# A change to a kernel

A Trainium2 kernel in Tile. Each change is traced through the code before it is run; then its result is given, and at the end why.

## The inputs

From the reference program:

~~~python
D_MODEL = 1024
BATCH = 1
SEQ = 256
DEPTH = 1
D_MIX = 1024
FOX_HEADS = 6
FOX_HEAD_DIM = 64
FOX_WIDTH = FOX_HEADS * FOX_HEAD_DIM
Q_BLOCK = 128
GLA_HEADS = 4
GLA_DV = 96
GLA_DK = 48
GLA_KWIDTH = GLA_HEADS * GLA_DK
GLA_VWIDTH = GLA_HEADS * GLA_DV
GLA_GATE_RANK = 16
GLA_GATE_TAU = 16.0
GLA_CHUNK = 64
POOL_WINDOWS = (2, 4, 8, 16)
POOL_GROUP = 64
POOL_WIDTH = len(POOL_WINDOWS) * POOL_GROUP
IN_SPLITS = (FOX_WIDTH, FOX_WIDTH, FOX_WIDTH, FOX_HEADS,
             GLA_KWIDTH, GLA_KWIDTH, GLA_VWIDTH, GLA_VWIDTH, GLA_GATE_RANK,
             POOL_WIDTH)
IN_OFFSETS = tuple(int(o) for o in np.cumsum(IN_SPLITS)[:-1])
N_IN = sum(IN_SPLITS)
FORGET_OFFSET = 3 * FOX_WIDTH
N_EXPERTS = 32
TOP_K = 4
D_EXPERT = 1024
SWIGLU_ALPHA = 1.702
SWIGLU_LIMIT = 7.0
MOE_BLOCK = 256
N_MOD = 6
LN_EPS = 1e-5
RMS_EPS = 1e-6
DEEPNORM_ALPHA = (2 * DEPTH) ** 0.25
DEEPNORM_BETA = (8 * DEPTH) ** -0.25
kernel_name = 'hybrid_fox_gla_pool_moe_deepnorm'
~~~

The reference program's inputs, by name, type and shape:

~~~text
x: float32 [1, 256, 1024]
c: float32 [1, 1024]
w_ada: float32 [1, 1024, 6144]
b_ada: float32 [1, 6144]
w_in: float32 [1, 1024, 2582]
b_in: float32 [1, 2582]
gla_w_a2: float32 [1, 16, 192]
gla_b_a: float32 [1, 192]
gla_norm_g: float32 [1, 384]
pool_w: float32 [1, 4, 64, 64]
pool_scale: float32 [1, 256]
w_out: float32 [1, 1024, 1024]
ln1_g: float32 [1, 1024]
ln1_b: float32 [1, 1024]
w_router: float32 [1, 1024, 32]
b_router: float32 [1, 32]
w_gate_up: float32 [1, 32, 1024, 2048]
b_gate_up: float32 [1, 32, 2048]
w_down: float32 [1, 32, 1024, 1024]
b_down: float32 [1, 32, 1024]
ln2_g: float32 [1, 1024]
ln2_b: float32 [1, 1024]
~~~

## The kernel

This version passes the check below. Parts that the changes do not touch are left out, as marked.

~~~python
from contextlib import ExitStack
import numpy as np
import concourse.bass as bass
import concourse.tile as tile
from concourse import mybir
from concourse._compat import with_exitstack
F32 = mybir.dt.float32
BF16 = mybir.dt.bfloat16
I32 = mybir.dt.int32
U32 = mybir.dt.uint32
AF = mybir.ActivationFunctionType
OP = mybir.AluOpType
AX = mybir.AxisListType
PSUM = bass.MemoryType.PSUM
P = 128
D = 1024
KT = D // P
S = 256
TT = S // P
NE = 32
TOPK = 4
# ... lines 22 to 29 stand in the diff
RANK = 16
TAU = 16.0
CH = 64
WINS = (2, 4, 8, 16)
PG = 64
# ... lines 35 to 37 left out
LN_EPS = 1e-5
RMS_EPS = 1e-6
NEG = -1e30
# ... lines 41 to 49 stand in the diff
R_ZB, R_BA, R_NG, R_G1, R_G2, R_L1G, R_L1B, R_L2G, R_L2B, R_END = 0, 4, 5, 6, 8, 10, 12, 14, 16, 18
def shape_constants():
    k = np.zeros((P, K_END), np.float32)
    i = np.arange(P)
    a, b = i[:, None], i[None, :]
    same = (a // CH) == (b // CH)
    k[:, K_ID:K_ID + P] = a == b
    k[:, K_TRIC:K_TRIC + P] = same & (a <= b)
    k[:, K_AFTC:K_AFTC + P] = same & (a > b)
    k[:, K_TRII:K_TRII + P] = a <= b
    k[:, K_TRII + P:K_TRII + 2 * P] = 1.0
    k[:, K_TRIS:K_TRIS + P] = a < b
    k[:, K_MASK + P:K_MASK + 2 * P] = np.where(b <= a, 0.0, NEG)
    k[:, K_IOTA:K_IOTA + CAP] = 1.0 + np.arange(CAP)
    k[:, K_E32:K_E32 + NE] = np.arange(NE)
    k[:, K_E4:K_E4 + P] = i[:, None] % 32 == 0
    k[:, K_I4:K_I4 + NE] = i[:, None] % 32 == np.arange(NE)
    s = np.arange(S)
    for w, win in enumerate(WINS):
        band = ((s[None, :] - a >= 0) & (s[None, :] - a < win)) / np.minimum(s + 1, win)[None, :]
        band = band - (s[None, :] == a)
        late = ((b - a >= 0) & (b - a < win)) / float(win) - (a == b)
# ... lines 72 to 81 stand in the diff
    rings = [ctx.enter_context(tc.tile_pool(name="ring", bufs=NA))]
    turn = [0]
    def ring_tile(name):
        i = 0
        if len(rings) > 1:
            i = int(turn[0] % (NA + NB) >= NA)
            turn[0] += 1
# ... lines 89 to 101 stand in the diff
    trii = kc[:, K_TRII:K_TRII + 2 * P]
    ones = kc[:, K_TRII + P:K_TRII + 2 * P]
    iota1 = kc[:, K_IOTA:K_IOTA + CAP]
# ... lines 105 to 111 stand in the diff
    gat = const.tile([P, TT, NE], F32, name="gat")
# ... lines 113 to 130 stand in the diff
        t = pool.tile([P, 8], F32, tag="rsq", name=name)
        V.tensor_scalar(t[:, :n], var, scale, eps, op0=OP.mult, op1=OP.add)
        G.tensor_tensor(o, t[:, :n], half[:, :n], op=OP.pow)
# ... lines 134 to 139 left out
    with tc.tile_pool(name="early", bufs=1) as ea, tc.tile_pool(name="late", bufs=1, side="right") as la_, \
            tc.tile_pool(name="pps", bufs=8, space=PSUM) as pps:
        def bank(name):
            return pps.tile([P, 512], F32, tag="b", name=name)
        ada, wz1 = [], []
        def load_ada1(cc):
            t = ring_tile(f"ada1_{cc}").rearrange("p (k s n) -> p k s n", k=KT, s=2)
            for h in range(2):
                SY.dma_start(t[:, :, h], w_ada[0, :, h * D + cc * 256:h * D + (cc + 1) * 256]
                             .rearrange("(k p) n -> p k n", p=P))
            ada.append(t.rearrange("p k s n -> p k (s n)"))
# ... lines 151 to 189 stand in the diff
                t = ring_tile(f"{nm}_{i}").rearrange("p (k n) -> p k n", n=D)
                SY.dma_start(t, w_ada[0, i * 512:(i + 1) * 512, j * D:(j + 1) * D].rearrange("(k p) n -> p k n", p=P))
# ... lines 192 to 210 stand in the diff
        V.tensor_mul(cond, cond, colv[:, 56:64])
        hT = la_.tile([P, KT, S], F32, tag="hT", name="hT")
        for q in range(4):
            b = bank(f"xT{q}").rearrange("p (k s) -> p k s", k=2)
            for kk in range(2):
# ... lines 216 to 221 left out
        zb = ea.tile([P, ZN + GKW + GVW], F32, name="zb")
        for r, c0, n in ((R_ZB, 0, 512), (R_ZB + 1, 512, 512), (R_ZB + 2, 1024, 512), (R_ZB + 3, 1536, ZN - 1536),
                         (R_BA, ZN, GKW), (R_NG, ZN + GKW, GVW)):
            b = bank(f"zb{r}")
            add_row(b[:, :n], r, n, True)
            A.copy(zb[:, c0:c0 + n], b[:, :n])
# ... lines 228 to 234 stand in the diff
                for k in range(KT):
                    g = slice(32 * (k // 2), 32 * (k // 2) + 32)
                    mm(b[g], cond[:, k:k + 1].to_broadcast([P, 32]), ada[cc][:, k], k % 2 == 0, k % 2 == 1)
                A.copy(part, b)
# ... lines 239 to 243 left out
            for q in range(4):
                mm(b[:, q // 2, q % 2], part[:, q * P:(q + 1) * P], kc[:, K_E4:K_E4 + P] if cc == 0 else ones, True, True)
            V.tensor_add(m1[:, :, 2 * cc:2 * cc + 2], b[:, :, :, 0],
                         colv[:, 0:16].rearrange("p (s k) -> p s k", s=2)[:, :, 2 * cc:2 * cc + 2])
            k = 2 * cc
# ... lines 249 to 275 stand in the diff
        G.memset(kz, 0.0)
        for m in range(6):
            for h2 in range(2):
                r = slice(64 * h2, 64 * h2 + 64)
                bias = colv[r, 48 + m:49 + m]
                src = pqk[m // 2][r, m % 2]
# ... lines 282 to 297 left out
        neg = ea.tile([P, TT, FH + GKW], F32, tag="tmp", name="neg")
        V.tensor_scalar(neg, lin, 0.0, None, op0=OP.min)
        V.scalar_tensor_tensor(lab, neg, 2.0, lin, op0=OP.mult, op1=OP.subtract)
        A.activation(lab, lab, AF.Exp)
        A.activation(lab, lab, AF.Ln, bias=1.0)
        V.tensor_sub(lab, neg, lab)
        ls = lab[:, :, 0:FH]
        la = lin[:, :, FH:]
# ... lines 306 to 313 left out
        for h in range(FH):
            r = 64 * (1 - h % 2)
            SY.dma_start(kz[r:r + 1, h], FT[h:h + 1])
        b = bank("pFq")
        mm(b[:, 0:FH], trii[:, :P], ls[:, 0], True, True)
        mm(b[:, FH:2 * FH], ones, ls[:, 0], True, False)
# ... lines 320 to 343 stand in the diff
        for a in range(2):
            b = bank(f"pq{a}")
            for j in range(2):
                r = slice(64 * j, 64 * j + 64)
                mm(b[r, :S], pw[r, a], pm[r, a], True, True)
            V.tensor_scalar(oT[:, 6 + a], b[:, :S], colv[:, 54 + a:55 + a], None, op0=OP.mult)
        ss = [ea.tile([P, FH, P], F32, tag="s0", name="sc0"), ea.tile([P, FH, S], F32, tag="s1", name="sc1")]
        for t in range(TT):
            n = (t + 1) * P
            s = ss[t]
            for h in range(FH):
                b = bank(f"ps{t}_{h}")
                mm(b[:, :n], qz[:, h, t * P:(t + 1) * P], kz[:, h, :n], True, True)
                V.scalar_tensor_tensor(s[:, h], b[:, :n], Fq[:, t * FH + h:t * FH + h + 1],
                                       kc[:, K_MASK + S - n:K_MASK + S], op0=OP.add, op1=OP.add)
            mx = ea.tile([P, FH], F32, tag="mx", name=f"mx{t}")
            V.tensor_reduce(mx, s, axis=AX.X, op=OP.max, negate=True)
            sm = ea.tile([P, FH], F32, tag="sm", name=f"sm{t}")
            for h in range(FH):
# ... lines 363 to 368 stand in the diff
                h = 2 * m + h2
                b = bank(f"ppT{h}")
                T.transpose(b[:, 0:P], ss[0][:, h], ident)
                for k in range(2):
                    T.transpose(b[:, (1 + k) * P:(2 + k) * P], ss[1][:, h, k * P:(k + 1) * P], ident)
                pT = ea.tile([P, 384], F32, tag=f"pT{h2}", name=f"pT{h}")
                A.copy(pT, b[:, :384])
                r = slice(64 * h2, 64 * h2 + 64)
                hd = slice(h * FD, (h + 1) * FD)
# ... lines 378 to 425 stand in the diff
            for n in range(3):
                t, r0 = n // 2, (n % 2) * CH
                b = bank(f"kv{a}{n}")
                mm(b[:, :192], kout[r0:r0 + CH, t, 2 * a:2 * a + 2, :].rearrange("p h d -> p (h d)"),
# ... lines 430 to 437 left out
        for t in range(TT):
            b = bank(f"at{t}").rearrange("p (h n) -> p h n", h=GH)
            at = la_.tile([P, GH, P], F32, tag=("eb", "kin")[t], name=f"at{t}")
# ... lines 441 to 455 left out
            ms = la_.tile([P, GH], F32, tag="ms", name=f"ms{t}")
            V.tensor_reduce(ms, sq.rearrange("p (h d) -> p h d", h=GH), axis=AX.X, op=OP.add)
            rs = la_.tile([P, GH], F32, tag="rsg", name=f"rsg{t}")
            rsqrt(rs, ms, 1.0 / GV, RMS_EPS, GH, la_, f"rtg{t}")
# ... lines 460 to 482 stand in the diff
            part = la_.tile([P, 512], F32, tag="part", name=f"row{j}")
            A.copy(part, b)
            b = bank(f"pcol{j}").rearrange("p (q m) -> p q m", q=4)
            for q in range(4):
                T.transpose(b[:, q], part[:, q * P:(q + 1) * P], ident)
            V.tensor_add(m2[:, j].rearrange("p (n q) -> p n q", n=2), b[:, :, 0:P:64].rearrange("p q n -> p n q"),
                         colv[:, 24 + 8 * j:32 + 8 * j].rearrange("p (n q) -> p n q", n=2))
        V.tensor_mul(hA, m2[:, 1], colv[:, 64:72])
        V.tensor_mul(hB, m2[:, 1], colv[:, 72:80])
        V.tensor_add(hB, hB, m2[:, 0])
# ... lines 493 to 499 stand in the diff
            for j in range(3):
                T.transpose(b[:, j], o_gla[:, t, j * P:(j + 1) * P], ident)
            A.copy(oT[:, 3:6, t * P:(t + 1) * P], b[:, 0:3])
        h2T = la_.tile([P, KT, S], F32, tag="hT", name="h2T")
        lgp = la_.tile([P, S], F32, name="lgp")
        lg = la_.tile([P, TT, NE], F32, name="lg")
        top = la_.tile([P, TT, 8], F32, name="top")
        tix = la_.tile([P, TT, 8], U32, name="tix")
        txf = la_.tile([P, TT, 8], F32, name="txf")
        ntop = la_.tile([P, TT], F32, name="ntop")
# ... lines 510 to 515 stand in the diff
                for k in (3, 4, 5):
                    mm(py[t][n], oT[:, k, t * P:(t + 1) * P], wo[k // 4][:, k % 4, n * 512:(n + 1) * 512], False, k == 5)
                y = xs[:, t, n * 512:(n + 1) * 512]
                V.scalar_tensor_tensor(y, y, ALPHA, py[t][n], op0=OP.mult, op1=OP.add)
# ... lines 520 to 525 left out
            for q in range(2):
# ... lines 527 to 530 left out
                for j in range(4):
                    k = 4 * q + j
                    o = h2T[:, k, t * P:(t + 1) * P]
                    if j % 2:
                        A.activation(o, b[:, j], AF.Identity, bias=hB[:, k:k + 1], scale=hA[:, k:k + 1])
                    else:
                        V.tensor_scalar(o, b[:, j], hA[:, k:k + 1], hB[:, k:k + 1], op0=OP.mult, op1=OP.add)
            b = bank(f"plg{t}")
# ... lines 539 to 577 stand in the diff
    wk = ctx.enter_context(tc.tile_pool(name="wk", bufs=2, side="right", reuse_waits="tile"))
    one = ctx.enter_context(tc.tile_pool(name="one", bufs=1, side="right", reuse_waits="tile"))
    g2p = one.tile([P, D], F32, name="g2p")
    bgu = one.tile([P, 512], F32, name="bgu")
    bdn = one.tile([NE, D], F32, tag="row", name="bdn")
# ... lines 583 to 603 left out
    def load_next():
        kind, e, f, a = jobs[done[0]]
        loaded.setdefault((kind, e), []).extend(f(*a))
        done[0] += 1
    def weights(kind, e):
        while len(loaded.get((kind, e), ())) < KT:
            load_next()
# ... lines 611 to 639 stand in the diff
            for kind in range(2):
                w = None if k == KT else up(k, kind)
                for hf in range(2):
                    o = gu[hf * 64:(hf + 1) * 64, kind]
# ... lines 644 to 653 left out
        A.activation(s, g, AF.Sigmoid, scale=SW_ALPHA)
        V.scalar_tensor_tensor(l, l, 1.0, g, op0=OP.add, op1=OP.mult)
        V.tensor_mul(l, l, s)
        return l
    def down(act, m, dn, yb, nm):
# ... lines 659 to 664 left out
        for f in range(KT):
            w = dn(f)
            for n in range(2):
                mm(b[n * 64:(n + 1) * 64], aT[:, f % 4, (f // 4) * 64:(f // 4) * 64 + 64],
                   w[:, n * 512:(n + 1) * 512], f == 0, f == KT - 1)
# ... lines 670 to 679 stand in the diff
            with tc.For_i(0, NE, 1) as e:
                n_e = nc.values_load(cnti[0:1, bass.ds(e, 1)], min_val=0, max_val=S)
                for pair in range(2):
                    with tc.If(n_e > CAP * (1 + 2 * pair)):
                        nm = f"x{pair}"
                        pc2 = one.tile([P, TT, 2], F32, tag="pc2", name=f"pc2{nm}")
                        gc2 = one.tile([P, TT, 2], F32, tag="gc2", name=f"gc2{nm}")
                        oh4 = one.tile([P, 4], F32, tag="oh4", name=f"oh4{nm}")
                        V.tensor_copy(oh4, ident[:, bass.ds(e * 4, 4)])
                        for m in range(2):
# ... lines 690 to 696 stand in the diff
                                t = one.tile([P, D], F32, tag="row", name=f"xu{nm}{m}_{k}_{kind}")
                                SY.dma_start(t, w_gate_up[0, bass.ds(e, 1), k * P:(k + 1) * P, kind * DE:(kind + 1) * DE]
                                             .rearrange("o k n -> (o k) n"))
                                return t
                            def dn(f):
                                t = one.tile([P, D], F32, tag="row", name=f"xd{nm}{m}_{f}")
                                SY.dma_start(t, w_down[0, bass.ds(e, 1), f * P:(f + 1) * P, :]
                                             .rearrange("o k n -> (o k) n"))
# ... lines 705 to 711 stand in the diff
        V.tensor_scalar(acc, w[0], cond[:, 0:1], None, op0=OP.mult)
        for k in range(1, KT):
            V.scalar_tensor_tensor(acc, w[k], cond[:, k:k + 1], acc, op0=OP.mult, op1=OP.add)
        for n in range(2):
            b = mps.tile([P, 512], F32, tag="m", name=f"pg2{n}")
            mm(b, ones, acc[:, n * 512:(n + 1) * 512], True, False)
            add_row(b, R_G2 + n, 512, False)
            V.tensor_scalar(g2p[:, n * 512:(n + 1) * 512], b, 1.0, None, op0=OP.add)
    def first_norm_rows():
        for i, r in enumerate((R_L1G, R_L1B)):
            for n in range(2):
                b = mps.tile([P, 512], F32, tag="m", name=f"pl{i}{n}")
                add_row(b, r + n, 512, True)
                for t in range(TT):
                    o, x1 = ax1[:, t, n * 512:(n + 1) * 512], n1[:, t, n * 512:(n + 1) * 512]
                    if i == 0:
                        V.scalar_tensor_tensor(o, x1, ALPHA, b, op0=OP.mult, op1=OP.mult)
                    else:
                        V.scalar_tensor_tensor(o, b, ALPHA, o, op0=OP.mult, op1=OP.add)
    def last_norm_rows():
        r = [wk.tile([P, D], F32, tag="yb", name="lnw0"), one.tile([P, D], F32, tag="row", name="lnw1")]
        for i, r0 in enumerate((R_L2G, R_L2B)):
            for n in range(2):
                b = mps.tile([P, 512], F32, tag="m", name=f"pln{i}{n}")
                add_row(b, r0 + n, 512, True)
                A.copy(r[i][:, n * 512:(n + 1) * 512], b)
        return r
    NP = NE // 2
    def slots(i):
        return dispatch(posm[:, :, 2 * i:2 * i + 2], gat[:, :, 2 * i:2 * i + 2], str(i))
    disp = {0: slots(0)}
    prev = None
    for i in range(NP):
# ... lines 745 to 778 stand in the diff
        V.tensor_add(r, r, ax1[:, t])
        st6 = one.tile([P, 2, 6], F32, tag=f"st{t}", name=f"st6{t}")
        for n in range(2):
            V.bn_stats(st6[:, n], r[:, n * 512:(n + 1) * 512])
        mu, rs = layer_norm_stats(st6, one, f"b{t}")
        V.tensor_scalar(r, r, mu, rs, op0=OP.subtract, op1=OP.mult)
# ... lines 785 to 805 stand in the diff
    r = run_bass_kernel_spmd(nc, [arrays], core_ids=[0])
    return r.results[0]["out_0"]
~~~

## The check

Each version is built for the chip and then run in the instruction-level simulator with its race detector on. The run must end, and the outputs must be finite and agree with the reference within bounds. A version can fail by a data race, a semaphore race, a deadlock, NaN or inf, wrong values, a read of memory that it has not written, or a refusal by the build. The simulator fills memory that was never written with NaN and refuses most reads of bytes that still belong to an earlier tile. Tile gives a tile its slot at its first write; tiles of one tag take their slots in the order in which the code first writes them, while other ready work may be reordered; a deadlock over slots is found when the kernel is built.

## Change 1, to the kernel above

~~~diff
--- before.py
+++ after.py
@@ -22,8 +22,8 @@
 DE = 1024
 CAP = 64
 NA, NB = 5, 3
-PAIR_MORE, PAIR_G2 = 2, 1
-PAIR_MORE, PAIR_G2 = 2, 1
+PAIR_MORE, PAIR_G2 = 6, 5
+PAIR_MORE, PAIR_G2 = 6, 5
 FH, FD = 6, 64
 GH, GK, GV = 4, 48, 96
 GKW, GVW = GH * GK, GH * GV
@@ -41,9 +41,8 @@
 C_FQ, C_FK, C_FV, C_FF = 0, 384, 768, 1152
 C_GQ, C_GK, C_GV, C_GR, C_GA, C_PU = 1158, 1350, 1542, 1926, 2310, 2326
 N_IN = 2582
-O_FV, O_FF, O_GQ, O_GK, O_GA, O_PU, O_GV, O_GR, ZN = 0, 384, 390, 582, 774, 790, 1046, 1430, 1814
-Z1 = 1024
-PU1 = Z1 - O_PU
+O_FF, O_GQ, O_GK, O_GA, O_PU, O_FV, O_GV, O_GR, ZN = 0, 6, 198, 390, 406, 662, 1046, 1430, 1814
+Z1, FV1 = 1024, 362
 K_ID, K_TRIC, K_AFTC, K_TRII, K_TRIS, K_MASK, K_IOTA = 0, 128, 256, 384, 640, 768, 1024
 K_E32, K_E4, K_I4, K_BAND = 1088, 1120, 1248, 1280
 K_END = K_BAND + 4 * 384
@@ -72,10 +71,17 @@
         k[:, K_BAND + w * 384:K_BAND + w * 384 + S] = band
         k[:, K_BAND + w * 384 + S:K_BAND + (w + 1) * 384] = late
     return k
+def packed_columns(c, b_ada, b_in, pool_scale, ln1_g, ln1_b, b_router):
+    v = [b_ada[0], b_in[0, :C_FV], pool_scale[0], c[0], ln1_g[0], ln1_b[0], np.pad(b_router[0], (0, P - NE))]
+    return np.ascontiguousarray(np.concatenate(v).reshape(-1, P).T)
+def packed_rows(b_ada, b_in, gla_b_a, gla_norm_g, ln1_g, ln1_b, ln2_g, ln2_b):
+    b = b_in[0]
+    v = [np.concatenate([b[C_FF:C_GV], b[C_GA:], b[C_FV:C_FF], b[C_GV:C_GA]]), gla_b_a[0], gla_norm_g[0], b_ada[0, 2 * D:3 * D],
+         b_ada[0, 5 * D:], ln1_g[0], ln1_b[0], ln2_g[0], ln2_b[0]]
+    return np.ascontiguousarray(np.concatenate([np.pad(a, (0, -len(a) % 512)) for a in v]).reshape(R_END, 512))
 @with_exitstack
-def block_kernel(ctx: ExitStack, tc, x, c, w_ada, b_ada, w_in, b_in, gla_w_a2, gla_b_a, gla_norm_g,
-                 pool_w, pool_scale, w_out, ln1_g, ln1_b, w_router, b_router, w_gate_up, b_gate_up,
-                 w_down, b_down, ln2_g, ln2_b, consts, out):
+def block_kernel(ctx: ExitStack, tc, x, w_ada, w_in, gla_w_a2, pool_w, w_out, w_router, w_gate_up, b_gate_up,
+                 w_down, b_down, cols, rows, consts, out):
     nc = tc.nc
     V, A, G, T, SY = nc.vector, nc.scalar, nc.gpsimd, nc.tensor, nc.sync
     const = ctx.enter_context(tc.tile_pool(name="const", bufs=1))
@@ -89,13 +95,8 @@
         return rings[i].tile([P, 4096], F32, tag="w", name=name)
     def mm(o, l, r, start, stop, **kw):
         T.matmul(o, l, r, start=start, stop=stop, skip_group_check=True, **kw)
-    stg = const.tile([80, P], F32, name="stg")
-    A.dma_start(stg[56:64], c.rearrange("o (a p) -> (o a) p", p=P))
-    A.dma_start(stg[0:48], b_ada.rearrange("o (a p) -> (o a) p", p=P))
-    A.dma_start(stg[48:54], b_in[:, 0:C_FV].rearrange("o (a p) -> (o a) p", p=P))
-    A.dma_start(stg[54:56], pool_scale.rearrange("o (a p) -> (o a) p", p=P))
-    A.dma_start(stg[64:72], ln1_g.rearrange("o (a p) -> (o a) p", p=P))
-    A.dma_start(stg[72:80], ln1_b.rearrange("o (a p) -> (o a) p", p=P))
+    colv = const.tile([P, 81], F32, name="colv")
+    A.dma_start(colv, cols)
     kc = const.tile([P, K_BAND], F32, name="kc")
     A.dma_start(kc, consts[:, 0:K_BAND])
     ident = kc[:, K_ID:K_ID + P]
@@ -105,7 +106,6 @@
     n1 = const.tile([P, TT, D], F32, name="n1")
     xs = n1
     ax1 = const.tile([P, TT, D], F32, name="ax1")
-    colv = const.tile([P, 80], F32, name="colv")
     hA = const.tile([P, KT], F32, name="hA")
     hB = const.tile([P, KT], F32, name="hB")
     posm = const.tile([P, TT, NE], F32, name="posm")
@@ -113,18 +113,13 @@
     gT = const.tile([NE, S], F32, name="gT")
     cond = const.tile([P, KT], F32, name="cond")
     cnti = const.tile([P, NE + 1], I32, name="cnti")
-    rows = const.tile([R_END, 512], F32, name="rows")
-    V.memset(rows, 0.0)
-    def load_rows(r, src):
-        n = src.shape[1]
-        full = n // 512
-        if full:
-            A.dma_start(rows[r:r + full], src[:, :full * 512].rearrange("o (a n) -> (o a) n", n=512))
-        if n % 512:
-            A.dma_start(rows[r + full:r + full + 1, :n % 512], src[:, full * 512:])
+    row_a = const.tile([R_G1, 512], F32, name="row_a")
+    row_b = const.tile([R_END - R_G1, 512], F32, name="row_b")
+    A.dma_start(row_a, rows[0:R_G1])
+    A.dma_start(row_b, rows[R_G1:])
     def add_row(o, r, n, start):
-        T.matmul(o, ident[:R_END, r:r + 1].to_broadcast([R_END, P]), rows[:, :n], start=start, stop=True,
-                 skip_group_check=True)
+        src, r, m = (row_a, r, R_G1) if r < R_G1 else (row_b, r - R_G1, R_END - R_G1)
+        T.matmul(o, ident[:m, r:r + 1].to_broadcast([m, P]), src[:, :n], start=start, stop=True, skip_group_check=True)
     half = const.tile([P, 8], F32, name="half")
     V.memset(half, -0.5)
     def rsqrt(o, var, scale, eps, n, pool, name):
@@ -151,39 +146,34 @@
         def load_z1(cc):
             t = ring_tile(f"wz1_{cc}")[:, 0:2 * (C_FV + Z1)].rearrange("p (k n) -> p k n", k=2)
             r = w_in[0, cc * 256:(cc + 1) * 256, :].rearrange("(k p) n -> p k n", p=P)
-            SY.dma_start(t[:, :, 0:C_GV], r[:, :, 0:C_GV])
-            SY.dma_start(t[:, :, C_GV:], r[:, :, C_GA:C_PU + PU1])
+            o = C_FV + FV1
+            SY.dma_start(t[:, :, 0:o], r[:, :, 0:o])
+            SY.dma_start(t[:, :, o:o + O_GA], r[:, :, C_FF:C_GV])
+            SY.dma_start(t[:, :, o + O_GA:], r[:, :, C_GA:])
             wz1.append(t)
         load_ada1(0)
         SY.dma_start(xs, x[0].rearrange("(t p) d -> p t d", p=P))
         load_z1(0)
-        load_rows(R_ZB, b_in[:, C_FV:C_FV + 512])
-        load_rows(R_ZB + 1, b_in[:, C_FV + 512:C_GV])
-        A.dma_start(rows[R_ZB + 1:R_ZB + 2, C_GV - C_FV - 512:512], b_in[:, C_GA:C_PU + PU1])
-        A.dma_start(rows[R_ZB + 2:R_ZB + 3, 0:256 - PU1], b_in[:, C_PU + PU1:])
-        A.dma_start(rows[R_ZB + 2:R_ZB + 3, 256 - PU1:], b_in[:, C_GV:C_GV + 256 + PU1])
-        A.dma_start(rows[R_ZB + 3:R_ZB + 4, 0:ZN - 1536], b_in[:, C_GV + 256 + PU1:C_GA])
-        for r, src in ((R_BA, gla_b_a), (R_NG, gla_norm_g)):
-            load_rows(r, src)
-        for cc in range(1, 4):
-            load_ada1(cc)
-            load_z1(cc)
         bandt = ea.tile([P, 4, 384], F32, tag="s1", name="bandt")
         wa2 = ea.tile([RANK, GKW], F32, name="wa2")
         pw = ea.tile([P, 2, PG], F32, name="pw")
         wr = la_.tile([P, KT, NE], F32, name="wr")
-        br = la_.tile([P, 1], F32, name="br")
-        V.memset(br, 0.0)
-        A.dma_start(wa2, gla_w_a2[0])
-        A.dma_start(bandt, consts[:, K_BAND:].rearrange("p (w n) -> p w n", w=4))
-        A.dma_start(pw, pool_w[0].rearrange("(a b) c d -> (b c) a d", b=2))
+        load_ada1(1)
+        load_ada1(2)
+        load_z1(1)
+        load_ada1(3)
+        load_z1(2)
+        load_z1(3)
+        SY.dma_start(wa2, gla_w_a2[0])
         wz2 = []
         for i in range(2):
             t = ring_tile(f"wz2_{i}")[:, 0:4 * (ZN - Z1)].rearrange("p (k n) -> p k n", k=4)
             r = w_in[0, i * 512:(i + 1) * 512, :].rearrange("(k p) n -> p k n", p=P)
-            SY.dma_start(t[:, :, 256 - PU1:], r[:, :, C_GV:C_GA])
-            SY.dma_start(t[:, :, 0:256 - PU1], r[:, :, C_PU + PU1:])
+            SY.dma_start(t[:, :, 384 - FV1:], r[:, :, C_GV:C_GA])
+            SY.dma_start(t[:, :, 0:384 - FV1], r[:, :, C_FV + FV1:C_FF])
             wz2.append(t)
+        SY.dma_start(bandt, consts[:, K_BAND:].rearrange("p (w n) -> p w n", w=4))
+        SY.dma_start(pw, pool_w[0].rearrange("(a b) c d -> (b c) a d", b=2))
         def load_cols(j, nm):
             ts = []
             for i in range(2):
@@ -192,19 +182,14 @@
                 ts.append(t)
             return ts
         ada_g1 = load_cols(2, "adag1")
-        for r, src in ((R_G1, b_ada[:, 2 * D:3 * D]), (R_G2, b_ada[:, 5 * D:]), (R_L1G, ln1_g), (R_L1B, ln1_b),
-                       (R_L2G, ln2_g), (R_L2B, ln2_b)):
-            load_rows(r, src)
+        ada_m = [load_cols(3, "adam0")]
         wo = []
         for i in range(2):
             t = ring_tile(f"wo{i}").rearrange("p (k n) -> p k n", n=D)
             SY.dma_start(t, w_out[0, i * 512:(i + 1) * 512, :].rearrange("(k p) n -> p k n", p=P))
             wo.append(t)
-        A.dma_start(wr, w_router[0].rearrange("(k p) n -> p k n", p=P))
-        A.dma_start(br[0:NE], b_router.rearrange("o n -> n o"))
-        pc = bank("pc")
-        T.transpose(pc[:, 0:80], stg, ident[:80, :80])
-        V.tensor_copy(colv, pc[:, 0:80])
+        ada_m.append(load_cols(4, "adam1"))
+        SY.dma_start(wr, w_router[0].rearrange("(k p) n -> p k n", p=P))
         V.tensor_scalar(colv[:, 8:16], colv[:, 8:16], 1.0, None, op0=OP.add)
         V.tensor_scalar(colv[:, 32:40], colv[:, 32:40], 1.0, None, op0=OP.add)
         A.activation(cond, colv[:, 56:64], AF.Sigmoid)
@@ -228,7 +213,7 @@
         m1 = la_.tile([P, 2, KT], F32, name="m1")
         pqk = [bank(f"pqk{i}").rearrange("p (a s) -> p a s", a=2) for i in range(3)]
         pzt = [[bank(f"pz{t}{n}") for n in range(2)] for t in range(TT)]
-        for cc in range(4):
+        def modulate(cc):
             part = la_.tile([P, 512], F32, tag="part", name=f"part{cc}")
             if cc == 0:
                 b = bank(f"pp{cc}")
@@ -249,27 +234,32 @@
             V.tensor_scalar(hT[:, k], hT[:, k], m1[:, 1, k:k + 1], m1[:, 0, k:k + 1], op0=OP.mult, op1=OP.add)
             k = 2 * cc + 1
             A.activation(hT[:, k], hT[:, k], AF.Identity, bias=m1[:, 0, k:k + 1], scale=m1[:, 1, k:k + 1])
-            for kk in range(2):
-                k = 2 * cc + kk
-                w = wz1[cc][:, kk]
-                for m in range(6):
-                    mm(pqk[m // 2][:, m % 2], w[:, m * P:(m + 1) * P], hT[:, k], k == 0 and m % 2 == 0, k == KT - 1)
-                for t in range(TT):
-                    for n in range(2):
-                        mm(pzt[t][n], hT[:, k, t * P:(t + 1) * P], w[:, C_FV + n * 512:C_FV + (n + 1) * 512],
-                           k == 0, k == KT - 1)
-        z1 = ea.tile([P, TT, Z1], F32, name="z1")
-        z2 = la_.tile([P, TT, ZN - Z1], F32, name="z2")
-        for t in range(TT):
-            for n in (1, 0):
-                V.tensor_add(z1[:, t, n * 512:(n + 1) * 512], pzt[t][n], zb[:, n * 512:(n + 1) * 512])
+        modulate(0)
+        for k in range(KT):
+            if k % 2 == 1 and k < KT - 1:
+                modulate(k // 2 + 1)
+            w = wz1[k // 2][:, k % 2]
+            for m in range(6):
+                mm(pqk[m // 2][:, m % 2], w[:, m * P:(m + 1) * P], hT[:, k], k == 0 and m % 2 == 0, k == KT - 1)
+            for t in range(TT):
+                for n in range(2):
+                    mm(pzt[t][n], hT[:, k, t * P:(t + 1) * P], w[:, C_FV + n * 512:C_FV + (n + 1) * 512],
+                       k == 0, k == KT - 1)
+        z1 = ea.tile([P, TT, O_GV], F32, name="z1")
+        z2 = la_.tile([P, TT, ZN - O_GV], F32, name="z2")
+        for t in range(TT):
+            h = 512 - FV1
+            V.tensor_add(z1[:, t, h:O_FV], pzt[t][1], zb[:, h:O_FV])
+            V.tensor_add(z1[:, t, 0:h], pzt[t][0][:, FV1:], zb[:, 0:h])
+        for t in range(TT):
+            V.tensor_add(z1[:, t, O_FV:Z1], pzt[t][0][:, 0:FV1], zb[:, O_FV:Z1])
         u_ff = z1[:, :, O_FF:O_FF + FH]
         u_gq = z1[:, :, O_GQ:O_GQ + GKW]
         u_gk = z1[:, :, O_GK:O_GK + GKW]
         u_ga = z1[:, :, O_GA:O_GA + RANK]
-        z_fv = z1[:, :, 0:384]
-        z_gv = z2[:, :, O_GV - Z1:O_GV - Z1 + GVW]
-        z_gr = z2[:, :, O_GR - Z1:]
+        z_fv = z1[:, :, O_FV:]
+        z_gv = z2[:, :, 0:GVW]
+        z_gr = z2[:, :, GVW:]
         qz = ea.tile([P, FH, S], F32, tag="qz", name="qz")
         kz = ea.tile([P, FH, S], F32, tag="kz", name="kz")
         G.memset(qz, 0.0)
@@ -320,24 +310,14 @@
         mm(b[:, FH:2 * FH], trii[:, :P], ls[:, 1], False, True)
         Fq = ea.tile([P, 2 * FH], F32, name="Fq")
         V.tensor_copy(Fq, b[:, :2 * FH])
-        for t in range(TT):
-            for n in range(2):
-                b = bank(f"py{t}{n}")
-                h = (ZN - Z1) // 2
-                for k in range(KT):
-                    mm(b[:, :h], hT[:, k, t * P:(t + 1) * P], wz2[k // 4][:, k % 4, n * h:(n + 1) * h], k == 0, k == KT - 1)
-                V.tensor_add(z2[:, t, n * h:(n + 1) * h], b[:, :h], zb[:, Z1 + n * h:Z1 + (n + 1) * h])
         oT = ax1.rearrange("p t (k s) -> p (t k) s", s=S)
-        pu3 = ea.tile([P, TT, PG], F32, name="pu3")
-        V.tensor_copy(pu3[:, :, 0:PU1 - 3 * PG], z1[:, :, O_PU + 3 * PG:])
-        V.tensor_copy(pu3[:, :, PU1 - 3 * PG:], z2[:, :, 0:256 - PU1])
         pm = ea.tile([P, 2, S], F32, tag="pm", name="pm")
         for a in range(2):
             b = bank(f"pp{a}")
             for j in range(2):
                 w = 2 * a + j
                 r = slice(64 * j, 64 * j + 64)
-                u = pu3 if w == 3 else z1[:, :, O_PU + w * PG:O_PU + (w + 1) * PG]
+                u = z1[:, :, O_PU + w * PG:O_PU + (w + 1) * PG]
                 mm(b[r, :S], u[:, 0], bandt[:, w, 0:S], True, False)
                 mm(b[r, P:S], u[:, 1], bandt[:, w, S:384], False, True)
             A.copy(pm[:, a], b[:, :S])
@@ -363,6 +343,55 @@
                 A.activation(s[:, h], s[:, h], AF.Exp, bias=mx[:, h:h + 1], accum_out=sm[:, h:h + 1])
             V.reciprocal(sm, sm)
             V.tensor_mul(s, s, sm[:, :, None].to_broadcast([P, FH, n]))
+        def padded(name):
+            t = la_.tile([P, TT, GH, 64], F32, tag=name, name=name)
+            G.memset(t, 0.0)
+            return t
+        eb, qin, kin, kout = padded("eb"), padded("qin"), padded("kin"), padded("kout")
+        tmp = ea.tile([P, TT, GKW], F32, tag="tmp", name="tmp")
+        def heads(a):
+            return a.rearrange("p t (h d) -> p t h d", h=GH)
+        pb = bank("pb").rearrange("p (t n) -> p t n", t=TT)
+        pa = bank("pa").rearrange("p (t n) -> p t n", t=TT)
+        for t in range(TT):
+            mm(pb[:, t, :GKW], kc[:, K_TRIC:K_TRIC + P], la[:, t], True, True)
+        for t in range(TT):
+            mm(pa[:, t, :GKW], kc[:, K_AFTC:K_AFTC + P], la[:, t], True, True)
+        for t in range(TT):
+            A.activation(eb[:, t, :, :GK], pb[:, t, :GKW].rearrange("p (h d) -> p h d", h=GH), AF.Exp)
+        A.activation(tmp, pb[:, :, :GKW], AF.Exp, scale=-1.0)
+        V.tensor_mul(kin[:, :, :, :GK], heads(u_gk), heads(tmp))
+        tmp2 = ea.tile([P, TT, GKW], F32, tag="pm", name="tmp2")
+        A.activation(tmp2, pa[:, :, :GKW], AF.Exp)
+        V.tensor_mul(kout[:, :, :, :GK], heads(u_gk), heads(tmp2))
+        for t in range(TT):
+            V.scalar_tensor_tensor(qin[:, t, :, :GK], u_gq[:, t].rearrange("p (h d) -> p h d", h=GH), GK ** -0.5,
+                                   eb[:, t, :, :GK], op0=OP.mult, op1=OP.mult)
+        def tr_pairs(src, name, split=False):
+            d = la_.tile([P, GH if split else 2, S], F32, name=name)
+            b = bank(f"p{name}").rearrange("p (a s) -> p a s", a=2)
+            for a in range(2):
+                for t in range(TT):
+                    T.transpose(b[:, a, t * P:(t + 1) * P], src[:, t, 2 * a:2 * a + 2, :].rearrange("p h d -> p (h d)"), ident)
+            if split:
+                G.memset(d, 0.0)
+                V.tensor_copy(d[0:64, 0:GH:2], b[0:64])
+                A.copy(d[64:P, 1:GH:2], b[64:P])
+            else:
+                V.tensor_copy(d, b)
+            return d
+        ebT, qT, kT = tr_pairs(eb, "ebT"), tr_pairs(qin, "qT", True), tr_pairs(kin, "kT")
+        for n in range(2):
+            for t in range(TT):
+                b = bank(f"py{t}{n}")
+                h = (ZN - Z1) // 2
+                for k in range(KT):
+                    mm(b[:, :h], hT[:, k, t * P:(t + 1) * P], wz2[k // 4][:, k % 4, n * h:(n + 1) * h], k == 0, k == KT - 1)
+                o = O_GV - Z1 if n == 0 else 0
+                V.tensor_add(z2[:, t, n * h + o - O_GV + Z1:(n + 1) * h - O_GV + Z1], b[:, o:h],
+                             zb[:, Z1 + n * h + o:Z1 + (n + 1) * h])
+                if n == 0:
+                    V.tensor_add(z1[:, t, Z1:], b[:, :o], zb[:, Z1:O_GV])
         for m in range(3):
             po = bank(f"po{m}")
             for h2 in range(2):
@@ -378,48 +407,10 @@
                 mm(po[r, 0:S], z_fv[:, 0, hd], pT[:, 0:S], True, False)
                 mm(po[r, P:S], z_fv[:, 1, hd], pT[:, S:384], False, True)
             V.tensor_copy(oT[:, m], po[:, :S])
-        def padded(name):
-            t = la_.tile([P, TT, GH, 64], F32, tag=name, name=name)
-            G.memset(t, 0.0)
-            return t
-        eb, qin, kin, kout = padded("eb"), padded("qin"), padded("kin"), padded("kout")
-        tmp = ea.tile([P, TT, GKW], F32, tag="tmp", name="tmp")
-        def heads(a):
-            return a.rearrange("p t (h d) -> p t h d", h=GH)
-        pb = bank("pb").rearrange("p (t n) -> p t n", t=TT)
-        pa = bank("pa").rearrange("p (t n) -> p t n", t=TT)
-        for t in range(TT):
-            mm(pb[:, t, :GKW], kc[:, K_TRIC:K_TRIC + P], la[:, t], True, True)
-        for t in range(TT):
-            mm(pa[:, t, :GKW], kc[:, K_AFTC:K_AFTC + P], la[:, t], True, True)
-        for t in range(TT):
-            A.activation(eb[:, t, :, :GK], pb[:, t, :GKW].rearrange("p (h d) -> p h d", h=GH), AF.Exp)
-        A.activation(tmp, pb[:, :, :GKW], AF.Exp, scale=-1.0)
-        V.tensor_mul(kin[:, :, :, :GK], heads(u_gk), heads(tmp))
-        tmp2 = ea.tile([P, TT, GKW], F32, tag="pm", name="tmp2")
-        A.activation(tmp2, pa[:, :, :GKW], AF.Exp)
-        V.tensor_mul(kout[:, :, :, :GK], heads(u_gk), heads(tmp2))
-        for t in range(TT):
-            V.scalar_tensor_tensor(qin[:, t, :, :GK], u_gq[:, t].rearrange("p (h d) -> p h d", h=GH), GK ** -0.5,
-                                   eb[:, t, :, :GK], op0=OP.mult, op1=OP.mult)
-        def tr_pairs(src, name, split=False):
-            d = la_.tile([P, GH if split else 2, S], F32, name=name)
-            b = bank(f"p{name}").rearrange("p (a s) -> p a s", a=2)
-            for a in range(2):
-                for t in range(TT):
-                    T.transpose(b[:, a, t * P:(t + 1) * P], src[:, t, 2 * a:2 * a + 2, :].rearrange("p h d -> p (h d)"), ident)
-            if split:
-                G.memset(d, 0.0)
-                V.tensor_copy(d[0:64, 0:GH:2], b[0:64])
-                A.copy(d[64:P, 1:GH:2], b[64:P])
-            else:
-                V.tensor_copy(d, b)
-            return d
         sg = ea.tile([P, TT, GVW], F32, tag="kz", name="sg")
         A.activation(sg, z_gr, AF.Sigmoid)
         V.tensor_mul(sg, sg, z_gr)
         V.tensor_mul(sg, sg, zb[:, None, ZN + GKW:].to_broadcast([P, TT, GVW]))
-        ebT, qT, kT = tr_pairs(eb, "ebT"), tr_pairs(qin, "qT", True), tr_pairs(kin, "kT")
         st = {}
         sts = ea.tile([P, 2, 3, 192], F32, tag="qz", name="sts")
         for a in range(2):
@@ -460,23 +451,25 @@
             og = o_gla[:, t].rearrange("p (h d) -> p h d", h=GH)
             V.tensor_mul(og, po[:, :GVW].rearrange("p (h d) -> p h d", h=GH), rs[:, :, None].to_broadcast([P, GH, GV]))
             V.tensor_mul(o_gla[:, t], o_gla[:, t], sg[:, t])
-        acc = la_.tile([P, D], F32, name="acc")
-        def ada_sum(ts):
+        def ada_sum(ts, nm):
+            acc = la_.tile([P, D], F32, tag="acc", name=f"acc{nm}")
             V.tensor_scalar(acc, ts[0][:, 0], cond[:, 0:1], None, op0=OP.mult)
             for k in range(1, KT):
                 V.scalar_tensor_tensor(acc, ts[k // 4][:, k % 4], cond[:, k:k + 1], acc, op0=OP.mult, op1=OP.add)
-        ada_sum(ada_g1)
+            return acc
+        acc = ada_sum(ada_g1, "g1")
         g1p = la_.tile([P, D], F32, name="g1p")
         for n in range(2):
             b = bank(f"pg1{n}")
             mm(b, ones, acc[:, n * 512:(n + 1) * 512], True, False)
             add_row(b, R_G1 + n, 512, False)
             V.tensor_scalar(g1p[:, n * 512:(n + 1) * 512], b, 1.0, None, op0=OP.add)
-        for i in range(2):
-            G.tensor_mul(wo[i], wo[i], g1p[:, None, :].to_broadcast([P, 4, D]))
+        for k in range(4):
+            V.tensor_mul(wo[0][:, k], wo[0][:, k], g1p)
+            G.tensor_mul(wo[1][:, (k + 2) % 4], wo[1][:, (k + 2) % 4], g1p)
         m2 = la_.tile([P, 2, KT], F32, name="m2")
         for j in range(2):
-            ada_sum(load_cols(3 + j, f"adam{j}"))
+            acc = ada_sum(ada_m[j], f"m{j}")
             b = bank(f"pr{j}")
             for n in range(2):
                 mm(b[64 * n:64 * n + 64], ones[:, 0:64], acc[:, n * 512:(n + 1) * 512], True, True)
@@ -493,7 +486,7 @@
         py = [[bank(f"py{t}{n}") for n in range(2)] for t in range(TT)]
         for t in range(TT):
             for n in range(2):
-                for i, k in enumerate((6, 7, 0, 1, 2)):
+                for i, k in enumerate((0, 1, 2, 6, 7)):
                     mm(py[t][n], oT[:, k, t * P:(t + 1) * P], wo[k // 4][:, k % 4, n * 512:(n + 1) * 512], i == 0, False)
         for t in range(TT):
             b = bank(f"tg{t}").rearrange("p (j s) -> p j s", j=4)
@@ -510,6 +503,7 @@
         ge = la_.tile([P, TT, TOPK], F32, name="ge")
         gs = la_.tile([P, TT], F32, name="gs")
         msel = la_.tile([P, TT, NE], F32, name="msel")
+        oh = []
         for t in range(TT):
             st6 = la_.tile([P, 2, 6], F32, tag="st", name=f"st{t}")
             for n in range(2):
@@ -539,39 +533,40 @@
             for k in range(KT):
                 g = slice(32 * (k // 2), 32 * (k // 2) + 32)
                 mm(b[g, :P], wr[:, k], h2T[:, k, t * P:(t + 1) * P], k % 2 == 0, k % 2 == 1)
-            V.tensor_scalar(lgp[:, t * P:(t + 1) * P], b[:, :P], br, None, op0=OP.add)
+            V.tensor_scalar(lgp[:, t * P:(t + 1) * P], b[:, :P], colv[:, 80:81], None, op0=OP.add)
             b = bank(f"plt{t}")
             mm(b[:, 0:NE], lgp[:, t * P:(t + 1) * P], kc[:, K_I4:K_I4 + NE], True, True)
             V.tensor_copy(lg[:, t], b[:, 0:NE])
             V.max(top[:, t], lg[:, t])
             V.max_index(tix[:, t], top[:, t], lg[:, t])
             V.tensor_copy(txf[:, t], tix[:, t])
-            V.tensor_scalar(ntop[:, t:t + 1], top[:, t, 0:1], -1.0, None, op0=OP.mult)
-            oh = la_.tile([P, TOPK, NE], F32, tag="oh", name=f"oh{t}")
-            ohg = la_.tile([P, TOPK, NE], F32, tag="ohg", name=f"ohg{t}")
-            V.tensor_tensor(oh, kc[:, None, K_E32:K_E32 + NE].to_broadcast([P, TOPK, NE]),
+            oh.append(la_.tile([P, TOPK, NE], F32, name=f"oh{t}"))
+            V.tensor_tensor(oh[t], kc[:, None, K_E32:K_E32 + NE].to_broadcast([P, TOPK, NE]),
                             txf[:, t, :TOPK, None].to_broadcast([P, TOPK, NE]), op=OP.is_equal)
-            V.tensor_reduce(msel[:, t], oh.rearrange("p j e -> p e j"), axis=AX.X, op=OP.add)
-            A.activation(ge[:, t], top[:, t, :TOPK], AF.Exp, bias=ntop[:, t:t + 1], accum_out=gs[:, t:t + 1])
-            V.reciprocal(gs[:, t:t + 1], gs[:, t:t + 1])
-            V.tensor_scalar(ge[:, t], ge[:, t], gs[:, t:t + 1], None, op0=OP.mult)
-            V.tensor_mul(ohg, oh, ge[:, t, :, None].to_broadcast([P, TOPK, NE]))
-            V.tensor_reduce(gat[:, t], ohg.rearrange("p j e -> p e j"), axis=AX.X, op=OP.add)
-        b = bank("ppos")
-        tris = kc[:, K_TRIS:K_TRIS + P]
-        mm(b[:, 0:NE], tris, msel[:, 0], True, True)
-        mm(b[:, NE:2 * NE], ones, msel[:, 0], True, False)
-        mm(b[:, NE:2 * NE], tris, msel[:, 1], False, True)
-        mm(b[:, 2 * NE:3 * NE], ones, msel[:, 0], True, False)
-        mm(b[:, 2 * NE:3 * NE], ones, msel[:, 1], False, True)
-        for t in range(TT):
-            V.scalar_tensor_tensor(posm[:, t], b[:, t * NE:(t + 1) * NE], 1.0, msel[:, t], op0=OP.add, op1=OP.mult)
-        V.tensor_copy(cnti[:, 0:NE], b[:, 2 * NE:3 * NE])
-        V.tensor_reduce(cnti[:, NE:NE + 1], b[:, 2 * NE:3 * NE], axis=AX.X, op=OP.max)
-        b = bank("pgT")
-        for t in range(TT):
-            T.transpose(b[:NE, t * P:(t + 1) * P], gat[:, t], ident)
-        V.tensor_copy(gT, b[:NE, :S])
+            V.tensor_reduce(msel[:, t], oh[t].rearrange("p j e -> p e j"), axis=AX.X, op=OP.add)
+            b = bank(f"ppos{t}")
+            if t:
+                mm(b[:, 0:NE], ones, msel[:, 0], True, False)
+            mm(b[:, 0:NE], kc[:, K_TRIS:K_TRIS + P], msel[:, t], t == 0, True)
+            V.scalar_tensor_tensor(posm[:, t], b[:, 0:NE], 1.0, msel[:, t], op0=OP.add, op1=OP.mult)
+        def finish_routing():
+            for t in range(TT):
+                V.tensor_scalar(ntop[:, t:t + 1], top[:, t, 0:1], -1.0, None, op0=OP.mult)
+                A.activation(ge[:, t], top[:, t, :TOPK], AF.Exp, bias=ntop[:, t:t + 1], accum_out=gs[:, t:t + 1])
+                V.reciprocal(gs[:, t:t + 1], gs[:, t:t + 1])
+                V.tensor_scalar(ge[:, t], ge[:, t], gs[:, t:t + 1], None, op0=OP.mult)
+                V.tensor_mul(oh[t], oh[t], ge[:, t, :, None].to_broadcast([P, TOPK, NE]))
+                V.tensor_reduce(gat[:, t], oh[t].rearrange("p j e -> p e j"), axis=AX.X, op=OP.add)
+            b = bank("pcnt")
+            for t in range(TT):
+                mm(b[:, 0:NE], ones, msel[:, t], t == 0, t == TT - 1)
+            V.tensor_copy(cnti[:, 0:NE], b[:, 0:NE])
+            V.tensor_reduce(cnti[:, NE:NE + 1], b[:, 0:NE], axis=AX.X, op=OP.max)
+            b = bank("pgT")
+            for t in range(TT):
+                T.transpose(b[:NE, t * P:(t + 1) * P], gat[:, t], ident)
+            V.tensor_copy(gT, b[:NE, :S])
+        finish_routing()
     rings.append(ctx.enter_context(tc.tile_pool(name="ring2", bufs=NB, reuse_waits="tile")))
     eps = ctx.enter_context(tc.tile_pool(name="eps", bufs=1, space=PSUM, reuse_waits="tile"))
     mps = ctx.enter_context(tc.tile_pool(name="mps", bufs=2, space=PSUM, reuse_waits="tile"))
@@ -611,29 +606,31 @@
         return loaded.pop((kind, e))
     def dispatch(pcol, gcol, nm):
         pp = wk.tile([P, TT, 2, CAP], F32, tag="pp", name=f"pp{nm}")
-        pg = wk.tile([P, TT, 2, CAP], F32, tag="pg", name=f"pg{nm}")
-        V.tensor_tensor(pp, pcol[:, :, :, None].to_broadcast([P, TT, 2, CAP]),
-                        iota1[:, None, None, :].to_broadcast([P, TT, 2, CAP]), op=OP.is_equal)
-        V.tensor_tensor(pg, pp, gcol[:, :, :, None].to_broadcast([P, TT, 2, CAP]), op=OP.mult)
+        for t in range(TT):
+            V.tensor_tensor(pp[:, t], pcol[:, t, :, None].to_broadcast([P, 2, CAP]),
+                            iota1[:, None, :].to_broadcast([P, 2, CAP]), op=OP.is_equal)
         xg = wk.tile([P, KT, P], F32, tag="xg", name=f"xg{nm}")
-        for q in range(2):
-            b = mps.tile([P, 4, P], F32, tag="m", name=f"pxg{nm}_{q}")
-            for j in range(4):
-                k = 4 * q + j
-                for t in range(TT):
-                    mm(b[:, j], n1[:, t, k * P:(k + 1) * P], pp[:, t].rearrange("p a s -> p (a s)"), t == 0, t == TT - 1)
-            for j in range(4):
-                k = 4 * q + j
-                if j % 2:
-                    A.activation(xg[:, k], b[:, j], AF.Identity, bias=hB[:, k:k + 1], scale=hA[:, k:k + 1])
-                else:
-                    V.tensor_scalar(xg[:, k], b[:, j], hA[:, k:k + 1], hB[:, k:k + 1], op0=OP.mult, op1=OP.add)
-        b = mps.tile([P, S], F32, tag="m", name=f"psg{nm}")
-        for t in range(TT):
-            T.transpose(b[:, t * P:(t + 1) * P], pg[:, t].rearrange("p a s -> p (a s)"), ident)
-        sg = wk.tile([P, S], F32, tag="sgt", name=f"sg{nm}")
-        A.copy(sg, b)
-        return xg, sg
+        bs = [mps.tile([P, 4, P], F32, tag="m", name=f"pxg{nm}_{q}") for q in range(2)]
+        for t in range(TT):
+            for k in range(KT):
+                mm(bs[k // 4][:, k % 4], n1[:, t, k * P:(k + 1) * P], pp[:, t].rearrange("p a s -> p (a s)"),
+                   t == 0 and k % 4 == 0, t == TT - 1)
+        for k in range(KT):
+            if k % 2:
+                A.activation(xg[:, k], bs[k // 4][:, k % 4], AF.Identity, bias=hB[:, k:k + 1], scale=hA[:, k:k + 1])
+            else:
+                V.tensor_scalar(xg[:, k], bs[k // 4][:, k % 4], hA[:, k:k + 1], hB[:, k:k + 1], op0=OP.mult, op1=OP.add)
+        def gates():
+            pg = wk.tile([P, TT, 2, CAP], F32, tag="pg", name=f"pg{nm}")
+            for t in range(TT):
+                V.tensor_tensor(pg[:, t], pp[:, t], gcol[:, t, :, None].to_broadcast([P, 2, CAP]), op=OP.mult)
+            b = mps.tile([P, S], F32, tag="m", name=f"psg{nm}")
+            for t in range(TT):
+                T.transpose(b[:, t * P:(t + 1) * P], pg[:, t].rearrange("p a s -> p (a s)"), ident)
+            sg = wk.tile([P, S], F32, tag="sgt", name=f"sg{nm}")
+            A.copy(sg, b)
+            return sg
+        return xg, gates
     def gate_up(xg, m, up, oh4, nm):
         gu = eps.tile([P, 2, 512], F32, tag="gu", name=f"gu{nm}")
         for k in range(KT + 1):
@@ -670,10 +667,10 @@
         V.tensor_copy(yb[m * CAP:(m + 1) * CAP, 0:512], b[0:64])
         A.copy(yb[m * CAP:(m + 1) * CAP, 512:1024], b[64:128])
     ya = eps.tile([P, TT, 2, 512], F32, name="ya")
-    def combine(sg, yb, last):
+    def combine(sg, yb, first=False):
         for t in range(TT):
             for n in range(2):
-                mm(ya[:, t, n], sg[:, t * P:(t + 1) * P], yb[:, n * 512:(n + 1) * 512], False, last)
+                mm(ya[:, t, n], sg[:, t * P:(t + 1) * P], yb[:, n * 512:(n + 1) * 512], first, True)
     def more_slots():
         top_count = nc.values_load(cnti[0:1, NE:NE + 1], min_val=0, max_val=S)
         with tc.If(top_count > CAP):
@@ -690,7 +687,8 @@
                             V.tensor_scalar(pc2[:, :, m:m + 1], posm[:, :, bass.ds(e, 1)],
                                             -float(CAP * (1 + 2 * pair + m)), None, op0=OP.add)
                             V.tensor_copy(gc2[:, :, m:m + 1], gat[:, :, bass.ds(e, 1)])
-                        xg, sg = dispatch(pc2, gc2, nm)
+                        xg, gates = dispatch(pc2, gc2, nm)
+                        sg = gates()
                         yb = wk.tile([P, D], F32, tag="yb", name=f"yb{nm}")
                         for m in range(2):
                             def up(k, kind):
@@ -705,7 +703,7 @@
                                 return t
                             act = gate_up(xg, m, up, oh4, f"{nm}{m}")
                             down(act, m, dn, yb, f"{nm}{m}")
-                        combine(sg, yb, False)
+                        combine(sg, yb)
     def last_scale():
         w = weights("gate2", 0)
         acc = one.tile([P, D], F32, tag="row", name="acc2")
@@ -745,34 +743,38 @@
         if i == PAIR_MORE:
             while done[0] < 12 * i + (2 if i >= PAIR_G2 else 0) + NA + NB:
                 load_next()
-            combine(*prev, False)
+            combine(*prev)
             prev = None
             more_slots()
             tc.no_sync_barrier()
             disp[i] = slots(i)
-        xg, sg = disp[i]
+        xg, gates = disp.pop(i)
         yb = wk.tile([P, D], F32, tag="yb", name=f"yb{i}")
         for m in range(2):
             e = 2 * i + m
             wu = weights("up", e)
             act = gate_up(xg, m, lambda k, kind: wu[k][:, kind * DE:(kind + 1) * DE], ident[:, 4 * e:4 * e + 4], str(e))
-            if e == 0:
-                for t in range(TT):
-                    for n in range(2):
-                        mm(ya[:, t, n], gT[:, t * P:(t + 1) * P], bdn[:, n * 512:(n + 1) * 512], True, False)
-                first_norm_rows()
-            elif m == 0 and prev is not None:
-                combine(*prev, False)
-            if m == 1 and i + 1 < NP and i + 1 != PAIR_MORE:
-                disp[i + 1] = slots(i + 1)
-            if m == 1 and i + 1 == NP:
-                lnw = last_norm_rows()
+            if m == 0:
+                sg = gates()
+                if prev is not None:
+                    combine(*prev, first=i == 1)
+                if i == 3:
+                    for t in range(TT):
+                        for n in range(2):
+                            mm(ya[:, t, n], gT[:, t * P:(t + 1) * P], bdn[:, n * 512:(n + 1) * 512], False, True)
+                if i == PAIR_G2 + 1:
+                    last_scale()
+            else:
+                if i + 1 < NP and i + 1 != PAIR_MORE:
+                    disp[i + 1] = slots(i + 1)
+                if i == 4:
+                    first_norm_rows()
+                if i + 1 == NP:
+                    lnw = last_norm_rows()
             wd = weights("down", e)
             down(act, m, lambda f: wd[f], yb, str(e))
-            if e == 2 * PAIR_G2 - 1:
-                last_scale()
         prev = (sg, yb)
-    combine(*prev, True)
+    combine(*prev)
     for t in range(TT):
         r = wk.tile([P, D], F32, tag="xg", name=f"r{t}")
         V.tensor_mul(r, ya[:, t].rearrange("p a b -> p (a b)"), g2p)
@@ -785,21 +787,22 @@
         V.tensor_mul(r, r, lnw[0])
         V.tensor_add(r, r, lnw[1])
         SY.dma_start(out[0, t * P:(t + 1) * P, :], r)
-_INS = ["x", "c", "w_ada", "b_ada", "w_in", "b_in", "gla_w_a2", "gla_b_a", "gla_norm_g", "pool_w", "pool_scale",
-        "w_out", "ln1_g", "ln1_b", "w_router", "b_router", "w_gate_up", "b_gate_up", "w_down", "b_down",
-        "ln2_g", "ln2_b"]
+_INS = ["x", "w_ada", "w_in", "gla_w_a2", "pool_w", "w_out", "w_router", "w_gate_up", "b_gate_up", "w_down", "b_down"]
+def laid_out(**a):
+    r = {n: np.ascontiguousarray(a[n]) for n in _INS}
+    r["cols"] = packed_columns(*(np.asarray(a[n]) for n in ("c", "b_ada", "b_in", "pool_scale", "ln1_g", "ln1_b", "b_router")))
+    r["rows"] = packed_rows(*(np.asarray(a[n]) for n in ("b_ada", "b_in", "gla_b_a", "gla_norm_g", "ln1_g", "ln1_b",
+                                                         "ln2_g", "ln2_b")))
+    r["consts"] = shape_constants()
+    return r
 def kernel(**inputs):
     import concourse.bacc as bacc
     from concourse.bass_utils import run_bass_kernel_spmd
     nc = bacc.Bacc("TRN2", target_bir_lowering=False, num_devices=1)
     arrays, args = {}, []
-    for name in _INS:
-        a = np.ascontiguousarray(inputs[name])
+    for name, a in laid_out(**inputs).items():
         arrays[f"in_{name}"] = a
         args.append(nc.dram_tensor(f"in_{name}", a.shape, mybir.dt.from_np(a.dtype), kind="ExternalInput").ap())
-    k = shape_constants()
-    arrays["in_consts"] = k
-    args.append(nc.dram_tensor("in_consts", k.shape, F32, kind="ExternalInput").ap())
     args.append(nc.dram_tensor("out_0", (1, S, D), F32, kind="ExternalOutput").ap())
     with tile.TileContext(nc) as tc:
         block_kernel(tc, *args)
~~~

### Trace

1. Hunks in order.
- `PAIR_MORE, PAIR_G2` go from 2, 1 to 6, 5.
- z columns are reordered: `O_FF` first, `O_FV` at 662, `O_GV` 1046, `FV1 = 362`.
- Host packing: `packed_columns` and `packed_rows` replace `stg`, `load_rows`, `br` and `rows`. `colv` becomes [P,81], and `row_a`, `row_b` are added.
- Ring (5 slots of 16 KiB): load order changes, `adam0` and `adam1` are loaded early.
- `modulate(cc)` is interleaved with the k loop. `z1` is 1046 wide and `z2` 768. `pu3` is gone.
- GLA preparation and the `wz2` matmuls move ahead of the PV loop.
- `ada_sum` returns a tile of tag `acc`. The `wo` scaling is split over V and G. The `py` order changes.
- Router: `oh` is a tile per t, `ppos{t}` is per t, `finish_routing` is added.
- `dispatch`: two `m` banks at once, start only at `k % 4 == 0`, gates deferred.
- `combine`: `first` flag. Main loop: bias at i == 3, `last_scale` at `i == PAIR_G2 + 1`, `first_norm_rows` at i == 4.
- Host argument list.

2. Packed columns. b_ada 6144/128 = 48, b_in 768/128 = 6, pool_scale 2, c 8, ln1_g 8, ln1_b 8, router 1: 81 in all. Column 54 is pool_scale, 56:64 c, 64:80 ln1, 80 the router bias, padded with zeros to 128. The reads `colv[:, 56:64]`, `colv[:, 80:81]` and `colv[:, 54 + a:55 + a]` match.

3. Packed rows. The z bias is 390 + 272 + 384 + 768 = 1814, padded to 4 rows. Then 1 + 1 + 2 + 2 + 2·4 = 14 more rows give 18 = `R_END`. `row_a` holds 6 rows and `row_b` 12. `ident[:m, r:r+1]` after the shift selects row r - 6. Correct.

4. z layout. `load_z1` puts 768 + 362 columns, then 390 from `C_FF:C_GV`, then 272 from `C_GA:`. 362 + 390 + 272 = 1024. Bank n = 0 columns 362:512 (150) go to z1 0:150, and bank 1 (512) to 150:662. `pzt[t][0][:, 0:362]` goes to 662:1024. The offsets 6, 198, 390, 406, 662 follow. For `wz2`, the first 22 columns are the FV rest and the next 768 are GV and GR. With h = 395: n = 0 writes z2 0:373 from b[22:395] and z1 1024:1046 from b[:22]; n = 1 writes z2 373:768. All of z1 and z2 is written before `z_fv`, `z_gv` or `z_gr` is read, since that read now follows the `wz2` loop. Closed.

5. Is the early ring order able to stall? The tiles are ada1_0, wz1_0, ada1_1, ada1_2, wz1_1, then ada1_3 after ada1_0, wz1_2 after wz1_0, wz1_3 after ada1_1. `modulate(3)` at k = 5 needs ada1_3, whose slot was freed by `modulate(0)`. wz1_2 needs wz1_0, freed at k = 1. Later, adag1 (2), adam0 (2), wo (2), adam1 (2): wo1 and adam1_0 take slots freed by the adag1 sum, and adam1_1 one freed by the first `m2` sum. None waits on a later reader of its own. Closed.

6. PSUM in the first phase: `pqk` 3 and `pzt` 4 hold seven banks, leaving one for the banks inside `modulate`, which are copied out in turn. The same peak held before with the chunk loop. The GLA `pb`, `pa` come after all seven are read. Closed.

7. Reused tags. `tmp` follows `neg`, whose last reader is the `lab` subtraction. `tmp2` takes `pm` after the pq matmuls. `sg` takes `kz` after the scores. `bandt` leaves `s1` before the scores write it. Space: z1 grows 176 bytes while `pu3` (512 bytes) goes. Closed.

8. `dispatch` banks. In t = 0, k = 0 starts bank 0 and k = 4 bank 1. By the Trainium skill's PSUM page the starting matmul clears the bits of the whole bank on the written quadrants, so k = 1..3 overwrite with start false. At t = 1 all add. Both `mps` buffers are held, then evacuated before `psg` or the down tiles need one. `pp` of pair i is released in `gates()` before `slots(i + 1)`. Closed.

9. `ya`. Pair 1 combines pair 0 with `first=True`, each of four whole banks getting start once. Bias at i == 3 uses start false and adds. `bdn` shares tag `row`, and its last reader at i == 3 precedes `more_slots` at 6. Closed.

10. Expert ring: how many tiles are outstanding at i == 6? A ring tile holds 4096 floats. An up row block is 2048 wide, so 2 per tile and 4 tiles; a down block is 1024 wide, so 4 per tile and 2 tiles. An expert is 6 jobs, a pair 12, gate2 2. This matches `12 * i + (2 if i >= PAIR_G2 else 0)`. There are NA + NB = 8 slots.
Before: at i = 2 the consumed jobs were 24 plus gate2's 2, because `last_scale()` ran after e == 1. Loading up to 26 + 8 = 34 left exactly 8 outstanding.
Now: at i = 6 pairs 0 to 5 have consumed 72. `last_scale()` sits at `if i == PAIR_G2 + 1:`, which is i = 6, m == 0, after this point. The loop `while done[0] < 72 + 2 + 8` loads to 82. Outstanding tiles are 82 - 72 = 10 for 8 slots.

11. Can the two surplus loads be satisfied? They need slots freed by readers of gate2 or of up 12 and its successors. Those readers are traced after `more_slots()` and `tc.no_sync_barrier()`, while the loads are traced before them. Can `last_scale` be hoisted? Its `acc2` uses tag `row` with one buffer, after the `row` tiles `xu`/`xd` inside the conditional block, and instructions do not interleave into such a block. So the hoist is closed off.

12. Does the place of gate2 in the unseen job list matter? The job list is among the left-out lines. If gate2 follows expert 9, as the `i >= PAIR_G2` term suggests, its jobs are 60 and 61. Jobs 62..67 serve expert 10, and job 68 (up of expert 11) is the eighth after 60, so it needs gate2's slot. `gate_up` of e = 11 needs job 68, and gate2 is read only after `more_slots`, at i = 6. That stalls inside pair 5. If gate2 is placed later, the count of 10 against 8 in step 10 still stands. Both placements end in a cycle over slots.

13. Remaining places. `finish_routing` writes `cnti` and `gT` before their readers. `ppos1` starts with `ones`, then adds. `wo[1][:, (k + 2) % 4]` covers all four slices. `lnw0` takes `yb` after pair 14 was combined. No fault.

14. Weighing: layouts, PSUM flags and tags close. The delayed `last_scale()` leaves gate2's tiles held across the barrier while the prefetch count treats them as consumed. This fault holds on every schedule and would be met as a slot cycle when the kernel is built. The remaining doubt is whether the scheduler can move the surplus loads past the barrier. The forecast is a deadlock.

Verdict before the run: it deadlocks (chance of passing: 23 in 100).

### Result

The version deadlocked.

~~~text
DeadlockException: Deadlock detected!
Tile d12_1_2288 (needed by I-2289, InstDMACopy from kernel.py::586) is waiting for a slot of tag 'w' of pool 'ring2' (bufs=3); all of that tag's slots are held by adag2_1_2098, d12_0_2286, g12_3_2284.
Tile g13_1_2292 (needed by I-2293, InstDMACopy from kernel.py::582) is waiting for a slot of tag 'w' of pool 'ring' (bufs=5); all of that tag's slots are held by adag2_0_2096, g12_0_2278, g12_1_2280, g12_2_2282, g13_0_2290.
If the tiles on a line above must be live at the same time, raise bufs= for their tag or give some of them another tag.
  line 807, in kernel: with tile.TileContext(nc) as tc:
~~~

## Trying a fix

Steps 10 and 11 found this fault: `adag2_0` and `adag2_1` hold one slot in each ring, so `d12_1` and `g13_1` are the two surplus loads. Reading gate2 in pair `PAIR_G2` makes the prefetch count true; lowering the count would leave both slots held.

~~~diff
--- before.py
+++ after.py
@@ -763,5 +763,5 @@
                         for n in range(2):
                             mm(ya[:, t, n], gT[:, t * P:(t + 1) * P], bdn[:, n * 512:(n + 1) * 512], False, True)
-                if i == PAIR_G2 + 1:
+                if i == PAIR_G2:
                     last_scale()
             else:
~~~

With `last_scale()` at i == 5, 74 jobs are consumed before i == 6, so loading to 82 leaves eight consecutive tiles, five and three by ring. gate2 likely follows expert 9, so it is already loaded. `acc2` takes tag `row` after the last `bdn` read at i == 3 and is released before `xu`. The remaining risk is a second fault, such as a race, that the build error hid; a pass is likely. Chance of passing: 80 in 100.

The patched version passed the check.

The run confirms that reading gate2 in pair 5 ends the slot cycle; the patched version was not run on a chip. The guess that gate2 follows expert 9 was not tested by itself. The patch cures the fault and gives up only the later place of `last_scale()`. Stopping the prefetch at 79 jobs, one tile before `d12_1`, is another place to mend by the code, untested.

## Why change 1 failed

The rule comes from the prefetch formula and the message: the loads traced ahead of a barrier may exceed the released tiles by at most NA + NB, and each pool's share must fit its own slots. Before the change, gate2 was read after expert 1, ahead of the prefetch at i = 2, so the formula counted only tiles that had been released.

On a chip. The build stops while the instructions are being ordered, so no program exists and nothing reaches a chip.

The trace in hindsight. The forecast of a deadlock was right; step 10 decided it with "10 for 8 slots", and step 11 supplied the order. Step 12 is false in "needs gate2's slot" and "That stalls inside pair 5": a tile takes any free slot of its turn's pool, and the message shows pair 5's weights gone and five of expert 12's six tiles in slots while both adag2 tiles are held. Step 5 makes the same slip, harmlessly, in "wz1_2 needs wz1_0": any freed slot of the ring serves, and `modulate(1)`, the reader of ada1_1, is traced before the k = 1 matmuls that last read wz1_0. Step 1 is false, also without harm, in saying that the `wz2` matmuls move ahead of the PV loop: they stood ahead of it before, and the change moves them later, behind the scores and the GLA preparation. Step 12 guessed at the left-out job list. Its placement after expert 9 fits the message: adag2_0 on the last turn of `ring` and g12_0 on the third are 6 turns apart modulo 8, which agrees with 14 turns, 2 for gate2 and 12 for pair 5, but does not prove them. The result settles step 14's doubt about moving the surplus loads past the barrier, and the patched version showed no second fault behind the deadlock.

To carry over. When the iteration that consumes a prefetched tile moves relative to a barrier or a load-ahead loop, recount released tiles at that point against the loop's formula and the number of ring slots, pool by pool.
